# NSA compressed-branch scores on the Tensor Engine, with the matching drain on the Vector Engine and the bank count on the Scalar Engine

A Trainium2 kernel in raw Bass, reviewed for correctness before it was run.

## The reference

~~~python
import jax, jax.numpy as jnp
from jax import lax
import numpy as np
D_MODEL = 1024
BATCH = 1
SEQ = 256
DEPTH = 2
N_A_LAYERS = DEPTH // 2
N_B_LAYERS = DEPTH - N_A_LAYERS
DN_ALPHA = (2 * DEPTH) ** 0.25
DN_BETA = (8 * DEPTH) ** -0.25
LN_EPS = 1e-5
RMS_EPS = 1e-6
NEG_INF = -1e30
Q_BLOCK = 128
NSA_HEADS = 16
NSA_KV_GROUPS = 4
NSA_GROUP_SIZE = NSA_HEADS // NSA_KV_GROUPS
NSA_HEAD_DIM = D_MODEL // NSA_HEADS
CMP_LEN = 32
CMP_STRIDE = 16
CMP_HIDDEN = 2 * NSA_HEAD_DIM
SEL_BLOCK = 64
SEL_TOPN = 16
FORCE_BONUS = 1e4
WINDOW = 512
NSA_Q_COLS = NSA_HEADS * NSA_HEAD_DIM
NSA_KV_COLS = NSA_KV_GROUPS * NSA_HEAD_DIM
NSA_IN_COLS = NSA_Q_COLS + 6 * NSA_KV_COLS + 3 * NSA_HEADS
MLA_HEADS = 16
MLA_NOPE = 64
MLA_ROPE = 32
MLA_V = 64
MLA_Q_LORA = 768
MLA_KV_LORA = 256
ROPE_THETA = 10000.0
PEER_HEADS = 8
PEER_NKEYS = 128
PEER_EXPERTS = PEER_NKEYS * PEER_NKEYS
PEER_QDIM = 256
PEER_HALF = PEER_QDIM // 2
PEER_TOPK = 16
PEER_CHUNK = 128
kernel_name = "yoco_nsa_mla_peer_deepnorm"
def layer_norm(x, g, b):
    xf = x.astype(jnp.float32)
    mu = xf.mean(-1, keepdims=True)
    var = jnp.square(xf - mu).mean(-1, keepdims=True)
    y = (xf - mu) * lax.rsqrt(var + LN_EPS)
    return (y * g.astype(jnp.float32) + b.astype(jnp.float32)).astype(x.dtype)
def rms_norm(x, g):
    xf = x.astype(jnp.float32)
    y = xf * lax.rsqrt(jnp.square(xf).mean(-1, keepdims=True) + RMS_EPS)
    return (y * g.astype(jnp.float32)).astype(x.dtype)
def masked_softmax(s, mask, axis=-1):
    s = jnp.where(mask, s.astype(jnp.float32), NEG_INF)
    p = jax.nn.softmax(s, axis=axis)
    return jnp.where(mask, p, 0.0)
def alibi_slopes(n):
    return jnp.asarray([2.0 ** (-8.0 * (h + 1) / n) for h in range(n)], jnp.float32)
def rope_cos_sin(seq, dim):
    inv = 1.0 / (ROPE_THETA ** (jnp.arange(0, dim, 2, dtype=jnp.float32) / dim))
    ang = jnp.arange(seq, dtype=jnp.float32)[:, None] * inv[None, :]
    return jnp.cos(ang), jnp.sin(ang)
def apply_rope(x, cos, sin):
    shp = (cos.shape[0],) + (1,) * (x.ndim - 3) + (cos.shape[1],)
    c, s = cos.reshape(shp), sin.reshape(shp)
    xf = x.astype(jnp.float32)
    x1, x2 = jnp.split(xf, 2, axis=-1)
    return jnp.concatenate([x1 * c - x2 * s, x2 * c + x1 * s], axis=-1).astype(x.dtype)
def cmp_to_sel_matrix(n_cmp, n_sel):
    start = np.arange(n_cmp)[:, None] * CMP_STRIDE
    bstart = np.arange(n_sel)[None, :] * SEL_BLOCK
    ov = np.clip(np.minimum(start + CMP_LEN, bstart + SEL_BLOCK) - np.maximum(start, bstart), 0, None)
    return (ov / CMP_LEN).astype(np.float32)
def nsa_compress(k, w1, w2, pe):
    B, S, G, dh = k.shape
    chunks = k.reshape(B, S // CMP_STRIDE, CMP_STRIDE, G, dh)
    w1r = w1.reshape(2, CMP_STRIDE, dh, CMP_HIDDEN)
    p_first = jnp.einsum('bnlgd,ldh->bngh', chunks, w1r[0])
    p_second = jnp.einsum('bnlgd,ldh->bngh', chunks, w1r[1])
    pe_term = jnp.einsum('ld,ldh->h', pe, w1.reshape(CMP_LEN, dh, CMP_HIDDEN))
    h = jax.nn.gelu(p_first[:, :-1] + p_second[:, 1:] + pe_term)
    return jnp.einsum('bngh,hd->bngd', h, w2)
def nsa_mixer(x, w_in, ck_w1, ck_w2, ck_pe, cv_w1, cv_w2, cv_pe, w_out):
    B, S, _ = x.shape
    G, R, dh = NSA_KV_GROUPS, NSA_GROUP_SIZE, NSA_HEAD_DIM
    proj = x @ w_in
    splits = np.cumsum([NSA_Q_COLS] + [NSA_KV_COLS] * 6).tolist()
    q, kc, vc, ks, vs, kw, vw, gates = jnp.split(proj, splits, axis=-1)
    q = q.reshape(B, S, G, R, dh)
    kc, vc, ks, vs, kw, vw = [a.reshape(B, S, G, dh) for a in (kc, vc, ks, vs, kw, vw)]
    gates = jax.nn.sigmoid(gates.astype(jnp.float32)).reshape(B, S, G, R, 3)
    kc_cmp = nsa_compress(kc, ck_w1, ck_w2, ck_pe)
    vc_cmp = nsa_compress(vc, cv_w1, cv_w2, cv_pe)
    n_cmp = S // CMP_STRIDE - 1
    cmp_end = jnp.arange(n_cmp) * CMP_STRIDE + (CMP_LEN - 1)
    n_sel = S // SEL_BLOCK
    top_n = min(SEL_TOPN, n_sel)
    sel_map = jnp.asarray(cmp_to_sel_matrix(n_cmp, n_sel))
    ks_blocks = ks.reshape(B, n_sel, SEL_BLOCK, G, dh).transpose(0, 3, 1, 2, 4)
    vs_blocks = vs.reshape(B, n_sel, SEL_BLOCK, G, dh).transpose(0, 3, 1, 2, 4)
    kw_pad = jnp.pad(kw, ((0, 0), (WINDOW, 0), (0, 0), (0, 0)))
    vw_pad = jnp.pad(vw, ((0, 0), (WINDOW, 0), (0, 0), (0, 0)))
    slopes = alibi_slopes(NSA_HEADS).reshape(G, R)
    scale = dh ** -0.5
    n_qb = S // Q_BLOCK
    def block_fn(i):
        b = i // n_qb
        q0 = (i % n_qb) * Q_BLOCK
        t = q0 + jnp.arange(Q_BLOCK)
        qb = lax.dynamic_slice(q, (b, q0, 0, 0, 0), (1, Q_BLOCK, G, R, dh))[0]
        gb = lax.dynamic_slice(gates, (b, q0, 0, 0, 0), (1, Q_BLOCK, G, R, 3))[0]
        kcb, vcb = kc_cmp[b], vc_cmp[b]
        dist_c = t[:, None] - cmp_end[None, :]
        s_c = jnp.einsum('tgrd,ngd->grtn', qb, kcb).astype(jnp.float32) * scale \
            - slopes[:, :, None, None] * dist_c.astype(jnp.float32)
        p_c = masked_softmax(s_c, dist_c >= 0)
        o_c = jnp.einsum('grtn,ngd->tgrd', p_c.astype(vcb.dtype), vcb)
        imp = jnp.einsum('grtn,nj->gtj', p_c, sel_map)
        blk_t = t // SEL_BLOCK
        j = jnp.arange(n_sel)
        eligible = j[None, :] <= blk_t[:, None]
        forced = (j[None, :] == 0) | (j[None, :] == blk_t[:, None]) | (j[None, :] == blk_t[:, None] - 1)
        imp = jnp.where(eligible, imp + jnp.where(forced, FORCE_BONUS, 0.0), NEG_INF)
        _, sel_idx = lax.top_k(imp, top_n)
        k_g = jax.vmap(lambda kk, ii: kk[ii])(ks_blocks[b], sel_idx)
        v_g = jax.vmap(lambda vv, ii: vv[ii])(vs_blocks[b], sel_idx)
        pos_s = sel_idx[..., None] * SEL_BLOCK + jnp.arange(SEL_BLOCK)
        dist_s = (t[None, :, None, None] - pos_s)[:, None]
        s_s = jnp.einsum('tgrd,gtnld->grtnl', qb, k_g).astype(jnp.float32) * scale \
            - slopes[:, :, None, None, None] * dist_s.astype(jnp.float32)
        p_s = masked_softmax(s_s, dist_s >= 0, axis=(-2, -1))
        o_s = jnp.einsum('grtnl,gtnld->tgrd', p_s.astype(v_g.dtype), v_g)
        kwb = lax.dynamic_slice(kw_pad, (b, q0, 0, 0), (1, WINDOW + Q_BLOCK, G, dh))[0]
        vwb = lax.dynamic_slice(vw_pad, (b, q0, 0, 0), (1, WINDOW + Q_BLOCK, G, dh))[0]
        s_pos = q0 - WINDOW + jnp.arange(WINDOW + Q_BLOCK)
        dist_w = t[:, None] - s_pos[None, :]
        mask_w = (dist_w >= 0) & (dist_w < WINDOW) & (s_pos[None, :] >= 0)
        s_w = jnp.einsum('tgrd,sgd->grts', qb, kwb).astype(jnp.float32) * scale \
            - slopes[:, :, None, None] * dist_w.astype(jnp.float32)
        p_w = masked_softmax(s_w, mask_w)
        o_w = jnp.einsum('grts,sgd->tgrd', p_w.astype(vwb.dtype), vwb)
        o = gb[..., 0:1] * o_c + gb[..., 1:2] * o_s + gb[..., 2:3] * o_w
        return o.reshape(Q_BLOCK, NSA_Q_COLS).astype(q.dtype)
    out = lax.map(block_fn, jnp.arange(B * n_qb)).reshape(B, S, NSA_Q_COLS)
    return out @ w_out
def mla_shared_kv(x, w_dkv, kv_norm_g, w_kr, w_uk, w_uv, cos, sin):
    c_kv = rms_norm(x @ w_dkv, kv_norm_g)
    k_rope = apply_rope(x @ w_kr, cos, sin)
    k_nope = jnp.einsum('bsc,chd->bshd', c_kv, w_uk)
    v = jnp.einsum('bsc,chd->bshd', c_kv, w_uv)
    return k_nope, k_rope, v
def mla_mixer(x, w_dq, q_norm_g, w_uq, w_out, k_nope, k_rope, v, cos, sin):
    B, S, _ = x.shape
    H = MLA_HEADS
    q = jnp.einsum('bsc,chd->bshd', rms_norm(x @ w_dq, q_norm_g), w_uq)
    q_nope = q[..., :MLA_NOPE]
    q_rope = apply_rope(q[..., MLA_NOPE:], cos, sin)
    scale = (MLA_NOPE + MLA_ROPE) ** -0.5
    n_qb = S // Q_BLOCK
    kpos = jnp.arange(S)
    def block_fn(i):
        b = i // n_qb
        q0 = (i % n_qb) * Q_BLOCK
        t = q0 + jnp.arange(Q_BLOCK)
        qn = lax.dynamic_slice(q_nope, (b, q0, 0, 0), (1, Q_BLOCK, H, MLA_NOPE))[0]
        qr = lax.dynamic_slice(q_rope, (b, q0, 0, 0), (1, Q_BLOCK, H, MLA_ROPE))[0]
        s = (jnp.einsum('thd,shd->hts', qn, k_nope[b]) + jnp.einsum('thd,sd->hts', qr, k_rope[b])).astype(jnp.float32) * scale
        p = masked_softmax(s, kpos[None, :] <= t[:, None])
        vb = v[b]
        o = jnp.einsum('hts,shd->thd', p.astype(vb.dtype), vb)
        return o.reshape(Q_BLOCK, H * MLA_V)
    out = lax.map(block_fn, jnp.arange(B * n_qb)).reshape(B, S, H * MLA_V)
    return out @ w_out
def peer_ffn(x, w_q, subkeys, u, v):
    B, S, D = x.shape
    T, K = PEER_CHUNK, PEER_TOPK
    xt = x.reshape(-1, T, D)
    def chunk_fn(xc):
        q = (xc @ w_q).reshape(T, PEER_HEADS, 2, PEER_HALF)
        s = jnp.einsum('thcd,hckd->thck', q, subkeys).astype(jnp.float32)
        sv, si = lax.top_k(s, K)
        cand = sv[:, :, 0, :, None] + sv[:, :, 1, None, :]
        cidx = si[:, :, 0, :, None] * PEER_NKEYS + si[:, :, 1, None, :]
        cs, cp = lax.top_k(cand.reshape(T, PEER_HEADS, K * K), K)
        eidx = jnp.take_along_axis(cidx.reshape(T, PEER_HEADS, K * K), cp, axis=-1)
        g = jax.nn.softmax(cs, axis=-1)
        ue, ve = u[eidx], v[eidx]
        a = jax.nn.gelu(jnp.einsum('td,thkd->thk', xc, ue).astype(jnp.float32))
        return jnp.einsum('thk,thkd->td', (g * a).astype(xc.dtype), ve)
    return lax.map(chunk_fn, xt).reshape(B, S, D)
def setup_inputs(seed: int = 0) -> dict:
    key = jax.random.key(seed)
    ks = iter(jax.random.split(key, 40))
    D = D_MODEL
    def nrm(shape, scale):
        return jax.random.normal(next(ks), shape, jnp.float32) * scale
    def gain(shape):
        return 1.0 + nrm(shape, 0.02)
    na, nb = N_A_LAYERS, N_B_LAYERS
    flat = CMP_LEN * NSA_HEAD_DIM
    return {
        "x": nrm((BATCH, SEQ, D), 1.0),
        "nsa_w_in": nrm((na, D, NSA_IN_COLS), D ** -0.5),
        "nsa_cmp_k_w1": nrm((na, flat, CMP_HIDDEN), flat ** -0.5),
        "nsa_cmp_k_w2": nrm((na, CMP_HIDDEN, NSA_HEAD_DIM), CMP_HIDDEN ** -0.5),
        "nsa_cmp_k_pe": nrm((na, CMP_LEN, NSA_HEAD_DIM), 0.1),
        "nsa_cmp_v_w1": nrm((na, flat, CMP_HIDDEN), flat ** -0.5),
        "nsa_cmp_v_w2": nrm((na, CMP_HIDDEN, NSA_HEAD_DIM), CMP_HIDDEN ** -0.5),
        "nsa_cmp_v_pe": nrm((na, CMP_LEN, NSA_HEAD_DIM), 0.1),
        "nsa_w_out": nrm((na, NSA_Q_COLS, D), DN_BETA * NSA_Q_COLS ** -0.5),
        "nsa_ln_g": gain((na, D)),
        "nsa_ln_b": nrm((na, D), 0.02),
        "mla_w_dkv": nrm((D, MLA_KV_LORA), D ** -0.5),
        "mla_kv_norm_g": gain((MLA_KV_LORA,)),
        "mla_w_kr": nrm((D, MLA_ROPE), D ** -0.5),
        "mla_w_uk": nrm((MLA_KV_LORA, MLA_HEADS, MLA_NOPE), MLA_KV_LORA ** -0.5),
        "mla_w_uv": nrm((MLA_KV_LORA, MLA_HEADS, MLA_V), MLA_KV_LORA ** -0.5),
        "mla_w_dq": nrm((nb, D, MLA_Q_LORA), D ** -0.5),
        "mla_q_norm_g": gain((nb, MLA_Q_LORA)),
        "mla_w_uq": nrm((nb, MLA_Q_LORA, MLA_HEADS, MLA_NOPE + MLA_ROPE), MLA_Q_LORA ** -0.5),
        "mla_w_out": nrm((nb, MLA_HEADS * MLA_V, D), DN_BETA * (MLA_HEADS * MLA_V) ** -0.5),
        "mla_ln_g": gain((nb, D)),
        "mla_ln_b": nrm((nb, D), 0.02),
        "peer_w_q": nrm((DEPTH, D, PEER_HEADS * PEER_QDIM), D ** -0.5),
        "peer_subkeys": nrm((DEPTH, PEER_HEADS, 2, PEER_NKEYS, PEER_HALF), PEER_HALF ** -0.5),
        "peer_u": nrm((DEPTH, PEER_EXPERTS, D), D ** -0.5),
        "peer_v": nrm((DEPTH, PEER_EXPERTS, D), DN_BETA),
        "peer_ln_g": gain((DEPTH, D)),
        "peer_ln_b": nrm((DEPTH, D), 0.02),
    }
def reference(x, nsa_w_in, nsa_cmp_k_w1, nsa_cmp_k_w2, nsa_cmp_k_pe, nsa_cmp_v_w1, nsa_cmp_v_w2,
              nsa_cmp_v_pe, nsa_w_out, nsa_ln_g, nsa_ln_b, mla_w_dkv, mla_kv_norm_g, mla_w_kr,
              mla_w_uk, mla_w_uv, mla_w_dq, mla_q_norm_g, mla_w_uq, mla_w_out, mla_ln_g, mla_ln_b,
              peer_w_q, peer_subkeys, peer_u, peer_v, peer_ln_g, peer_ln_b):
    S = x.shape[1]
    cos, sin = rope_cos_sin(S, MLA_ROPE)
    h = x
    k_nope = k_rope = v_shared = None
    for layer in range(DEPTH):
        if layer < N_A_LAYERS:
            a = layer
            mix = nsa_mixer(h, nsa_w_in[a], nsa_cmp_k_w1[a], nsa_cmp_k_w2[a], nsa_cmp_k_pe[a],
                            nsa_cmp_v_w1[a], nsa_cmp_v_w2[a], nsa_cmp_v_pe[a], nsa_w_out[a])
            h = layer_norm(DN_ALPHA * h + mix, nsa_ln_g[a], nsa_ln_b[a])
        else:
            if layer == N_A_LAYERS:
                k_nope, k_rope, v_shared = mla_shared_kv(h, mla_w_dkv, mla_kv_norm_g, mla_w_kr,
                                                         mla_w_uk, mla_w_uv, cos, sin)
            bi = layer - N_A_LAYERS
            mix = mla_mixer(h, mla_w_dq[bi], mla_q_norm_g[bi], mla_w_uq[bi], mla_w_out[bi],
                            k_nope, k_rope, v_shared, cos, sin)
            h = layer_norm(DN_ALPHA * h + mix, mla_ln_g[bi], mla_ln_b[bi])
        ffn = peer_ffn(h, peer_w_q[layer], peer_subkeys[layer], peer_u[layer], peer_v[layer])
        h = layer_norm(DN_ALPHA * h + ffn, peer_ln_g[layer], peer_ln_b[layer])
    return h
_drawn_inputs = setup_inputs
def setup_inputs(seed=0):
    import zlib
    import numpy as np
    out = dict(_drawn_inputs(seed))
    spreads = {}
    factors = {'nsa_cmp_k_pe': 4.221, 'mla_kv_norm_g': 7.425, 'mla_q_norm_g': 8.0}
    for name, (base, spread) in spreads.items():
        noise = np.random.default_rng([zlib.crc32(name.encode()), seed]).standard_normal(out[name].shape)
        drawn = base * np.exp(spread * noise) if base else spread * noise
        out[name] = __import__('jax').numpy.asarray(drawn.astype(out[name].dtype))
    for name, factor in factors.items():
        out[name] = (out[name] * factor).astype(out[name].dtype)
    return out
~~~

## The kernel before

This version failed with a data race:

~~~text
PsumBankConflict: PSUM bank conflict (core 0): PE WRITE(p_bank1) and the earlier PE WRITE(p_bank1) both use PSUM bank 5, partitions 0-31, and nothing orders them: the earlier instruction is PE instruction #234 and engine PE is only synchronized with PE instructions through #230. PSUM collision: two Tensor Engine matmuls from different row tiles (stationary operands at SBUF partitions 0 and 64, tiling mode 64x128) write the same PSUM bank quadrant (partitions 0-127 and 0-127) without ordering. The PE array runs different row tiles of one tiling mode concurrently; on trn2 this is NRT error 1004 (PSUM_COLLISION) at 4 or more fp32 columns per matmul and silently wrong sums at 1-2 columns. Order the two with a semaphore wait, or put them on different banks. (neuron-cc's scheduler fences such pairs, in a pass concourse does not run; Tile serializes the accesses to each PSUM bank.)
Prior Instruction I-813 :  PE Matmult out=[dt.float32@p_bank1_set+48:[[512, 128], [1, 16]]] in=[dt.float32@t_ring_set+9216:[[16384, 64], [1, 16]], dt.float32@t_ring_set+4864:[[16384, 64], [1, 128]]] start_tensor_calc=True stop_tensor_calc=True tile_size=(64, 128) tile_position=(0, 0) 
Current Instruction I-814 :  PE Matmult out=[dt.float32@p_bank1_set+64:[[512, 128], [1, 16]]] in=[dt.float32@t_ring_set+1057792:[[16384, 64], [1, 16]], dt.float32@t_ring_set+1052672:[[16384, 64], [1, 128]]] start_tensor_calc=True stop_tensor_calc=True tile_size=(64, 128) tile_position=(64, 0) 
~~~

Parts that the change does not touch are left out, as marked.

~~~python
import concourse.bass as bass
import numpy as np
from concourse import mybir
from concourse.alu_op_type import AluOpType as ALU
from contextlib import ExitStack
F32 = mybir.dt.float32
U32 = mybir.dt.uint32
ACT = mybir.ActivationFunctionType
AX = mybir.AxisListType
P = 128
D = 1024
KD = D // P
SEQ = 256
TILES = SEQ // P
HEADS = 16
HD = 64
GROUPS = 4
CMP_STRIDE = 16
CMP_LEN = 32
NCMP = SEQ // CMP_STRIDE
NSA_SCALE = HD ** -0.5
ROPE = 32
HALF = ROPE // 2
QK = HD + ROPE
KV_LORA = 256
Q_LORA = 768
MLA_SCALE = QK ** -0.5
PH = 8
TOPK = 16
NKEYS = 128
EXPERTS = NKEYS * NKEYS
ALPHA = 4.0 ** 0.25
LN_EPS = 1e-5
RMS_EPS = 1e-6
MASKED = -1.0e30
LOWEST = -3.0e38
RUN = [TOPK // (i + 1) for i in range(TOPK)]
RUN_AT = [sum(RUN[:i]) for i in range(TOPK)]
NCAND = sum(RUN)
SLOTS = 8
WSLOTS = 3
WCOLS = 4096
NSA_CHUNKS = [("kvc", 4096), ("ck1", 2048), ("cv1", 2048), ("ksw", 4096), ("q0", 4096), ("q1", 4096),
              ("vsw", 4096), ("gate", KD * 48), ("wo0", 4096), ("wo1", 4096)]
PEER_W = KD * 256 + 2 * NKEYS
PEER_CHUNKS = [(f"pq{c}", PEER_W) for c in range(PH)]
MLA_CHUNKS = [("dkv", KD * (KV_LORA + ROPE)), ("uk", 2048), ("uv", 2048), ("dq0", KD * 384), ("dq1", KD * 384),
              ("uq0", 3072), ("uq1", 3072), ("uq2", 3072), ("mo0", 4096), ("mo1", 4096)]
LAYERS = [NSA_CHUNKS + PEER_CHUNKS, MLA_CHUNKS + PEER_CHUNKS]
# ... lines 50 to 59 left out
CONST = {}
# ... lines 61 to 66 left out
NCONST = _at
class Banks:
    def __init__(self):
        self.n = 0
    def take(self):
        n = self.n
        self.n += 1
        return n % 3, n // 3
    def skip(self, k):
        self.n += k
def spread(ap, axis, n):
# ... lines 78 to 81 left out
def trunk_kernel(nc, x, xT, weights, consts, alibi, ln_params, experts0, experts1, out):
    ctx = ExitStack()
    with ctx:
        def sb(name, shape, dt=F32):
            return ctx.enter_context(nc.sbuf_tensor("t_" + name, shape, dt))
        def pb(name, shape):
            return ctx.enter_context(nc.psum_tensor("p_" + name, shape, F32))
        def sem(name):
            return ctx.enter_context(nc.semaphore(name))
# ... lines 91 to 100 left out
        S = sb("S", [P, 2, 2, 2 * P])
# ... lines 102 to 228 left out
        ITEMS = 2 * TILES * PH
        LN_LOAD = [0, 0, 1, 2, 3, 4, 5, 5]
        LN_ROW = [0, 2, 1, 2, 1, 3]
        NSA_UNITS = 2 * HEADS // 2
        MLA_UNITS = HEADS // 2
# ... lines 234 to 259 left out
        def _(pe):
# ... lines 261 to 267 left out
            def release(n=1):
                chunk_end.extend([((banks.n - 1) % 3, (banks.n - 1) // 3)] * n)
            def fill():
                b, use = banks.take()
                if use:
                    pe.wait_ge(bank_drained[b], use)
                return b, use
            def drained(b, use):
                pe.wait_ge(bank_drained[b], use + 1)
            def transposed_projection(w, cols, src, b, at, k_tiles, tokens):
                for k in range(k_tiles):
                    last = nc.tensor.matmul(bank[b][:, at:at + tokens.stop - tokens.start], w[:, k, cols],
                                            src[:, k, tokens], start=k == 0, stop=k == k_tiles - 1)
                return last
            def tile_transposes(src, n, width=P):
                uses = []
                for k in range(n):
# ... lines 285 to 288 left out
                    if k % 4 == 3 or k == n - 1:
                        last.then_inc(bank_filled[b], 1)
                return uses
            def natural(src, tokens, w, cols, k_tiles, n):
                b, use = fill()
                for k in range(k_tiles):
                    last = nc.tensor.matmul(bank[b][:, 0:n], src[:, k, tokens], w[:, k, cols], start=k == 0, stop=k == k_tiles - 1)
                last.then_inc(bank_filled[b], 1)
                return b, use
            def attention(first, units, key_blocks, q_of, k_of, v_of):
                lo = 2 * P - key_blocks * P
                T_use = {}
                def scores(u):
                    b, _ = fill()
                    for r in range(2):
                        last = nc.tensor.matmul(bank[b][:, r * 2 * P + lo:(r + 1) * 2 * P], q_of(u, r), k_of(u, r),
                                                start=True, stop=True)
                    last.then_inc(bank_filled[b], 1)
                def transposes(u):
                    b, use = fill()
                    T_use[u] = (b, use)
                    pe.wait_ge(probs_ready, first + u + 1)
                    for r in range(2):
                        for kb in range(key_blocks):
                            c = r * key_blocks + kb
                            last = nc.tensor.transpose(bank[b][:, c * P:(c + 1) * P],
                                                       probs[:, (first + u) % 2, r, lo + kb * P:lo + (kb + 1) * P], ident)
                    last.then_inc(bank_filled[b], 1)
                def values(u):
                    if u % 4 == 0 and (first + u) // 4:
# ... lines 319 to 343 left out
            def peer_scores(tiles, uses):
# ... lines 345 to 349 left out
                def query(c):
# ... lines 351 to 355 left out
                    for i in range(2):
                        last = transposed_projection(wq, slice(i * P, (i + 1) * P), hT, b, i * n, KD, slice(lo, hi))
                    last.then_inc(bank_filled[b], 1)
                def score(c):
                    b, _ = fill()
                    drained(*Q_use[c])
                    for i in range(2):
                        for j in range(len(tiles)):
                            at = (i * len(tiles) + j) * NKEYS
                            last = nc.tensor.matmul(bank[b][:, at:at + NKEYS], pqT[:, c % 2, i, j * P:(j + 1) * P],
                                                    W[c][:, KD * 256 + i * NKEYS:KD * 256 + (i + 1) * NKEYS], start=True, stop=True)
                    last.then_inc(bank_filled[b], 1)
                    release()
                return query, score
# ... lines 370 to 381 left out
            for v in range(2):
                b, use = fill()
                kvc_use.append((b, use))
                for i in range(2):
                    last = transposed_projection(w, slice((2 * v + i) * P, (2 * v + i + 1) * P), hT, b, i * SEQ, KD, both)
                last.then_inc(bank_filled[b], 1)
            release()
            hidden = []
            for v in range(2):
# ... lines 391 to 397 left out
                for l in range(16):
                    last = nc.tensor.matmul(bank[b][:, 0:GROUPS * (NCMP - 1)], w[:, l, :],
                                            rows[:, :, l // 8:l // 8 + NCMP - 1, l % 8], start=l == 0, stop=l == 15)
                last.then_inc(bank_filled[b], 1)
                release()
            w = chunk().rearrange("p (k n) -> p k n", k=KD)
            for n in range(2):
                b, _ = fill()
                for i in range(2):
                    last = transposed_projection(w, slice((2 * n + i) * P, (2 * n + i + 1) * P), hT, b, i * SEQ, KD, both)
                last.then_inc(bank_filled[b], 1)
            release()
            b, use = fill()
            drained(*hidden[0])
            for par in range(2):
                last = nc.tensor.matmul(bank[b][par * HD:(par + 1) * HD, 0:2 * NCMP], w2k,
                                        hk.rearrange("p (a e) n -> p e a n", e=2)[:, par, :, :], start=True, stop=True)
            last.then_inc(bank_filled[b], 1)
            b, use = fill()
            drained(*hidden[1])
            for g in range(GROUPS):
                last = nc.tensor.matmul(bank[b][:, g * HD:(g + 1) * HD], hv[:, g, :, :].rearrange("p j n -> p (j n)"), w2v,
                                        start=True, stop=True)
            last.then_inc(bank_filled[b], 1)
            for _ in range(2):
                w = chunk().rearrange("p (k n) -> p k n", k=KD)
                for n in range(2):
                    b, use = fill()
                    for i in range(2):
                        last = transposed_projection(w, slice((2 * n + i) * P, (2 * n + i + 1) * P), hT, b, i * SEQ, KD, both)
                    last.then_inc(bank_filled[b], 1)
                release()
            w = chunk().rearrange("p (k n) -> p k n", k=KD)
            for t in range(TILES):
                natural(hT, slice(t * P, (t + 1) * P), w, slice(0, 512), KD, 512)
            release()
            w = chunk()[:, 0:KD * 48].rearrange("p (k n) -> p k n", k=KD)
            for t in range(TILES):
                last_use = natural(hT, slice(t * P, (t + 1) * P), w, slice(0, 48), KD, 48)
            release()
            for back in range(3):
                n = banks.n - 1 - back
                pe.wait_ge(bank_drained[n % 3], n // 3 + 1)
            wo = []
            uses = []
            for t in range(TILES):
                tok = slice(t * P, (t + 1) * P)
                def head(hh):
                    g, r = hh // 4, hh % 4
                    return (g % 2) * HD, g // 2, r
                b, use = fill()
                for hh in range(HEADS):
                    p0, a, r = head(hh)
                    last = nc.tensor.matmul(bank[b][:, hh * NCMP:(hh + 1) * NCMP], qT[p0:p0 + HD, a * 4 + r, tok],
                                            kcT[p0:p0 + HD, a, :], start=True, stop=True)
                last.then_inc(bank_filled[b], 1)
                b, use = fill()
                pe.wait_ge(cmp_probs, t + 1)
                for g in range(GROUPS):
                    last = nc.tensor.transpose(bank[b][:, g * P:(g + 1) * P],
                                               pc[:, 4 * g:4 * g + 4, :].rearrange("p h n -> p (h n)"), ident)
                last.then_inc(bank_filled[b], 1)
                T_use = (b, use)
                for half in range(2):
                    b, use = fill()
                    if half == 0:
                        drained(*T_use)
                    for i in range(2):
                        g = 2 * half + i
                        last = nc.tensor.matmul(bank[b][:, i * 256:(i + 1) * 256], pcT[:, g, :],
                                                vblk[:, g, :, :].rearrange("p j d -> p (j d)"), start=True, stop=True)
                    last.then_inc(bank_filled[b], 1)
                def q_of(u, r):
                    p0, a, rr = head(2 * (u % 8) + r)
                    return qT[p0:p0 + HD, a * 4 + rr, tok]
                def k_of(u, r):
                    p0, a, _ = head(2 * (u % 8) + r)
                    return kswT[p0:p0 + HD, u // 8, a, 0:(t + 1) * P]
                def v_of(u, r, kb):
                    c = (u // 8) * 256 + (2 * (u % 8) + r) // 4 * HD
                    return vsw[:, kb, c:c + HD]
                attention(unit0("nsa", t), list(range(NSA_UNITS)), t + 1, q_of, k_of, v_of)
                pe.wait_ge(mixed_ready, t + 1)
                uses = tile_transposes(mixed, KD)
                if t == 0:
                    wo = [chunk().rearrange("p (k n) -> p k n", k=KD) for _ in range(2)]
                for use in uses:
                    drained(*use)
                for half in range(2):
                    natural(mixedT, slice(0, P), wo[half], slice(0, 512), KD, 512)
                if t == TILES - 1:
                    release(2)
            uses = []
            for t in range(TILES):
                uses += transpose_h(t, t + 1)
            peer_slices(range(TILES), uses, list(range(PH)))
            def mla_slices(t):
                tok = slice(t * P, (t + 1) * P)
                s0 = slice(0, P)
                def latent_keys():
                    for use in transpose_h(t, peer_ln(t)):
                        drained(*use)
                    w = chunk()[:, 0:KD * (KV_LORA + ROPE)].rearrange("p (k n) -> p k n", k=KD)
                    natural(hT, tok, w, slice(0, KV_LORA + ROPE), KD, KV_LORA + ROPE)
                    release()
                    b, use = fill()
                    pe.wait_ge(latent_ready, 2 * t + 1)
                    for k in range(2):
                        nc.tensor.transpose(bank[b][:, k * P:(k + 1) * P], ckv[:, k * P:(k + 1) * P], ident)
                    nc.tensor.transpose(bank[b][0:QK, 2 * P:3 * P], ropeT[:], ident).then_inc(bank_filled[b], 1)
                    drained(b, use)
                def keys_values():
                    w = chunk()[:, 0:2048].rearrange("p (k n) -> p k n", k=2)
                    for n in range(2):
                        b, _ = fill()
                        for i in range(4):
                            last = transposed_projection(w, slice((4 * n + i) * P, (4 * n + i + 1) * P), ckvT, b, i * P, 2, s0)
                        last.then_inc(bank_filled[b], 1)
                    release()
                    w = chunk()[:, 0:2048].rearrange("p (k n) -> p k n", k=2)
# ... lines 518 to 538 left out
                def attention_a():
                    pe.wait_ge(q_rotated, t + 1)
                    for n in range(4):
                        b, use = fill()
                        for i in range(4):
                            hh = 4 * n + i
                            last = nc.tensor.transpose(bank[b][0:QK, i * P:(i + 1) * P], q_nat[:, hh * QK:(hh + 1) * QK], ident)
                        last.then_inc(bank_filled[b], 1)
                    drained(b, use)
                    attention(unit0("mla", t), list(range(4)), t + 1, q_of, k_of, v_of)
# ... lines 549 to 586 left out
        def _(sp):
            sp.dma_start(hT[:], xT).then_inc(xT_loaded, 16)
            for n, (off, width) in enumerate(plan):
                if n >= WSLOTS:
                    b, use = chunk_end[n - WSLOTS]
                    sp.wait_ge(bank_filled[b], use + 1)
                src = weights[off:off + P * width].rearrange("(p w) -> p w", p=P)
                sp.dma_start(wring[:, n % WSLOTS, 0:width], src).then_inc(w_loaded[n % WSLOTS], 16)
            for t in range(TILES):
                sp.wait_ge(ln_done, peer_ln(2 + t))
# ... lines 597 to 599 left out
        def _(act):
            banks = Banks()
            def full():
                b, use = banks.take()
                act.wait_ge(bank_filled[b], use + 1)
                return b
            def drain(dst, n=512):
                b = full()
                nc.scalar.activation(dst, bank[b][:, 0:n], ACT.Copy).then_inc(bank_drained[b], 1)
            def load_ln(n):
                row = LN_ROW[n]
# ... lines 611 to 621 left out
            def drain_hT(t):
                for n in range(2):
                    b = full()
                    nc.scalar.activation(hT[:, 4 * n:4 * n + 4, t * P:(t + 1) * P],
                                         bank[b][:].rearrange("p (k t) -> p k t", k=4), ACT.Copy).then_inc(bank_drained[b], 1)
            def drain_mixedT():
                for n in range(2):
# ... lines 629 to 641 left out
            def peer_drains(tiles, part):
                n = len(tiles) * P
                def query(c):
                    b = full()
                    nc.scalar.activation(pqT[:, c % 2, :, 0:n], bank[b][:, 0:2 * n].rearrange("p (i t) -> p i t", i=2),
                                         ACT.Copy).then_inc(bank_drained[b], 1)
                def score(c):
                    b = full()
                    src = bank[b][:, 0:2 * n].rearrange("p (i j k) -> p j i k", i=2, j=len(tiles))
                    for j, t in enumerate(tiles):
                        last = nc.scalar.activation(keyscore[:, t, 2 * c:2 * c + 2, :], src[:, j, :, :], ACT.Copy)
                    last.then_inc(bank_drained[b], 1)
                query(part[0])
                for c in part:
# ... lines 656 to 658 left out
            act.dma_start(cst[:], consts).then_inc(const_loaded, 16)
            act.dma_start(h[:], x.rearrange("(t p) d -> p t d", p=P)).then_inc(x_loaded, 16)
            act.dma_start(bias, alibi).then_inc(alibi_loaded, 16)
            load_ln(0)
            for v in range(2):
                b = full()
                src = bank[b][:].rearrange("p (a u par) -> p a u par", a=2, par=2)
                dst = kc2[:, v, :, :].rearrange("p (a e) u -> p e a u", e=2)
                for e in range(2):
                    for par in range(2):
                        last = nc.scalar.activation(dst[par * HD:(par + 1) * HD, e, :, :],
                                                    src[e * HD:(e + 1) * HD, :, :, par], ACT.Copy)
                        if e + par == 2:
                            last.then_inc(bank_drained[b], 1)
            act.wait_ge(zeroed, 1)
            for v in range(2):
                b = full()
                nc.scalar.activation(pe_bias[:, v:v + 1], bank[b][:, 64:65], ACT.Copy).then_inc(pe_done, 1)
                act.wait_ge(pe_done, v + 1)
                src = bank[b][:, 0:GROUPS * (NCMP - 1)].rearrange("p (g n) -> p g n", g=GROUPS)
                for j in range(1 if v == 0 else 4):
                    dst = hk[:, :, 0:NCMP - 1] if v == 0 else hv[:, :, j, 0:NCMP - 1]
                    last = nc.scalar.activation(dst, src, ACT.Gelu_apprx_tanh, bias=pe_bias[:, v:v + 1])
                last.then_inc(bank_drained[b], 1)
            for br in range(2):
                drain(kswT[:, br, :, :].rearrange("p a t -> p (a t)"))
            drain(kcT.rearrange("p a n -> p (a n)"), 2 * NCMP)
            b = full()
            for j in range(4):
                q = slice(32 * j, 32 * j + 32)
                last = nc.scalar.activation(vblk[q, :, j, :], bank[b][q, 0:GROUPS * HD].rearrange("p (g d) -> p g d", g=GROUPS),
                                            ACT.Copy)
            last.then_inc(bank_drained[b], 1)
            for n in range(4):
                drain(qT[:, 2 * n:2 * n + 2, :].rearrange("p j t -> p (j t)"))
            for t in range(TILES):
                drain(vsw[:, t, :])
            for t in range(TILES):
                b = full()
                nc.scalar.activation(gates[:, t, :, :].rearrange("p b h -> p (b h)"), bank[b][:, 0:3 * HEADS], ACT.Exp,
                                     scale=-1.0).then_inc(bank_drained[b], 1)
            for t in range(TILES):
                banks.skip(4)
                act.wait_ge(cmp_ready, t + 1)
                nc.scalar.activation(sc_exp, sc_raw, ACT.Exp, scale=NSA_SCALE).then_inc(cmp_exp, 1)
                attention(unit0("nsa", t), range(NSA_UNITS), t + 1, NSA_SCALE, lambda u, r: (1 + u // 8, 2 * (u % 8) + r))
                drain_mixedT()
                banks.skip(2)
                layer_norm_root(t)
            for t in range(TILES):
                drain_hT(t)
            peer_drains(range(TILES), list(range(PH)))
            def gate_exps(item):
                act.wait_ge(gate_in_ready, item + 1)
                nc.scalar.activation(gate_e[:, item % 2, :], gate_in[:, item % 2, :], ACT.Exp,
                                     accum_out=gate_sum[:, item % 2:item % 2 + 1]).then_inc(gate_e_ready, 1)
            def mla_slices(t):
                def latent_keys():
                    drain_hT(t)
                    drain(ckv, KV_LORA + ROPE)
                    rms_root(2 * t + 1)
                    b = full()
                    for k in range(2):
                        nc.scalar.activation(ckvT[:, k, :], bank[b][:, k * P:(k + 1) * P], ACT.Copy, scale=kv_gain[:, k:k + 1])
                    nc.scalar.activation(kT[HD:QK, :, t * P:(t + 1) * P], spread(bank[b][HD:QK, 2 * P:3 * P], 1, HEADS),
                                         ACT.Copy).then_inc(bank_drained[b], 1)
                def keys_values():
                    for n in range(2):
                        b = full()
                        src = bank[b][:].rearrange("p (i s) -> p i s", i=4)
                        dst = kT[0:HD, 8 * n:8 * n + 8, t * P:(t + 1) * P].rearrange("p (i e) s -> p e i s", e=2)
                        for e in range(2):
                            last = nc.scalar.activation(dst[:, e, :, :], src[e * HD:(e + 1) * HD, :, :], ACT.Copy)
                        last.then_inc(bank_drained[b], 1)
                    for n in range(2):
                        drain(vM[:, t, n * 512:(n + 1) * 512])
                    for n in range(2):
                        drain(cq[:, n * 384:(n + 1) * 384], 384)
                    rms_root(2 * t + 2)
                    for n, w in ((0, 4), (1, 2)):
                        b = full()
                        for k in range(w):
                            last = nc.scalar.activation(cqT[:, 4 * n + k, :], bank[b][:, k * P:(k + 1) * P], ACT.Copy,
                                                        scale=q_gain[:, 4 * n + k:4 * n + k + 1])
                        last.then_inc(bank_drained[b], 1)
                def queries():
                    for n in range(3):
                        drain(q_nat[:, n * 512:(n + 1) * 512])
                def attention_a():
                    for n in range(4):
                        b = full()
                        nc.scalar.activation(mlaqT(t)[:, 4 * n:4 * n + 4, :].rearrange("p h t -> p (h t)"), bank[b][0:QK, :],
                                             ACT.Copy).then_inc(bank_drained[b], 1)
                    attention(unit0("mla", t), range(4), t + 1, MLA_SCALE, lambda u, r: (0, 2 * u + r))
                def attention_b():
# ... lines 754 to 780 left out
        def _(dve):
            banks = Banks()
            chain = [0]
            def link(ins):
                chain[0] += 1
                ins.then_inc(dve_chain, 1)
                dve.wait_ge(dve_chain, chain[0])
            def full():
                b, use = banks.take()
                dve.wait_ge(bank_filled[b], use + 1)
                return b, use
            def attention(first, units, key_blocks, scale, table_of, finish):
                lo = 2 * P - key_blocks * P
                def scores(u, place):
                    n = first + u
                    b, use = place
                    dve.wait_ge(bank_filled[b], use + 1)
                    for r in range(2):
                        last = nc.vector.tensor_tensor_reduce(
                            out=S[:, n % 2, r, lo:2 * P], in0=bank[b][:, r * 2 * P + lo:(r + 1) * 2 * P], in1=table_of(u, r)[:, lo:2 * P],
                            scale=1.0, scalar=LOWEST, op0=ALU.add, op1=ALU.max, accum_out=row_max[:, n % 2 * 2 + r:n % 2 * 2 + r + 1])
                    last.then_inc(bank_drained[b], 1)
                    dve.wait_ge(bank_drained[b], use + 1)
                    nc.vector.tensor_scalar(neg_max[:, n % 2 * 2:n % 2 * 2 + 2], row_max[:, n % 2 * 2:n % 2 * 2 + 2], -scale, None,
                                            ALU.mult).then_inc(scores_ready, 1)
                def drain_T(u):
                    b, use = full()
                    w = 2 * key_blocks * P
                    nc.vector.tensor_copy(probsT[:, (first + u) % 2, 0:2 * key_blocks, :].rearrange("p b t -> p (b t)"),
                                          bank[b][:, 0:w]).then_inc(bank_drained[b], 1)
                scores(units[0], banks.take())
                for u in units:
# ... lines 813 to 818 left out
            def layer_norm(e, t, halves):
# ... lines 820 to 822 left out
                for half in range(2):
                    src, before, after = halves(half)
                    before()
                    sl = slice(half * 512, (half + 1) * 512)
                    ins = nc.vector.scalar_tensor_tensor(out=y[:, sl], in0=y[:, sl], scalar=ALPHA, in1=src, op0=ALU.mult, op1=ALU.add)
                    after(ins)
                for half in range(2):
                    ins = nc.vector.bn_stats(stat[:, half, :], y[:, half * 512:(half + 1) * 512])
                link(ins)
                link(nc.vector.bn_aggr(moments, stat))
                nc.vector.tensor_scalar(rstd, moments[:, 1:2], LN_EPS, None, ALU.add).then_inc(var_ready, 1)
                dve.wait_ge(std_ready, e + 1)
                link(nc.vector.reciprocal(rstd, std))
                link(nc.vector.tensor_scalar(y, y, moments[:, 0:1], rstd, ALU.subtract, ALU.mult))
                dve.wait_ge(ln_loaded, 16 * (LN_LOAD[e] + 1))
                link(nc.vector.tensor_tensor(y, y, lnp[:, 0, :], ALU.mult))
                nc.vector.tensor_tensor(y, y, lnp[:, 1, :], ALU.add).then_inc(ln_done, 1)
            def bank_halves():
                def halves(half):
                    b, use = banks.take()
                    def before():
                        dve.wait_ge(bank_filled[b], use + 1)
                    def after(ins):
                        ins.then_inc(bank_drained[b], 1)
                        dve.wait_ge(bank_drained[b], use + 1)
                    return bank[b][:], before, after
                return halves
            def acc_halves(phase):
                def halves(half):
                    def before():
                        dve.wait_ge(slot_free, SLOTS + (phase + 1) * PH * TOPK)
                    def after(ins):
                        if half:
                            ins.then_inc(acc_read, 1)
                            dve.wait_ge(acc_read, phase + 1)
                    return acc[:, half * 512:(half + 1) * 512], before, after
                return halves
            dve.wait_ge(const_loaded, 16)
            banks.skip(14)
            for t in range(TILES):
                b, use = banks.take()
                dve.wait_ge(bank_drained[b], use + 1)
                g = gates[:, t, :, :]
                link(nc.vector.tensor_scalar(g, g, 1.0, None, ALU.add))
            dve.wait_ge(alibi_loaded, 16)
            for t in range(TILES):
                b, use = full()
                src = bank[b][:, 0:HEADS * NCMP].rearrange("p (h n) -> p h n", h=HEADS)
                nc.vector.tensor_tensor(sc_raw, src, cmp_bias[:, t, :, :], ALU.add).then_inc(bank_drained[b], 1)
                dve.wait_ge(bank_drained[b], use + 1)
                link(nc.vector.reduce_max(cmp_max, sc_raw, AX.X))
                nc.vector.tensor_tensor(sc_raw, sc_raw, spread(cmp_max, 2, NCMP), ALU.subtract).then_inc(cmp_ready, 1)
                dve.wait_ge(cmp_exp, t + 1)
                nc.vector.reduce_sum(row_sum[:, 0, :], sc_exp, AX.X)
                if t == 0:
                    dve.wait_ge(zeroed, 1)
                nc.vector.tensor_tensor(pc[:, :, 0:NCMP], sc_exp, spread(cmp_mask[:, t, :], 1, HEADS), ALU.mult).then_inc(cmp_probs, 1)
                b, use = full()
                nc.vector.tensor_copy(pcT.rearrange("p g t -> p (g t)"), bank[b][:]).then_inc(bank_drained[b], 1)
                def coefficients(br, hs):
                    link(nc.vector.tensor_tensor(denom[:, br, hs], gates[:, t, br, hs], row_sum[:, br, hs], ALU.mult))
                    link(nc.vector.reciprocal(coef[:, br, hs], denom[:, br, hs]))
                coefficients(0, slice(0, HEADS))
                mix = mixed.rearrange("p (h d) -> p h d", h=HEADS)
                for half in range(2):
                    b, use = full()
                    hs = slice(8 * half, 8 * half + 8)
                    nc.vector.tensor_tensor(mix[:, hs, :], bank[b][:].rearrange("p (h d) -> p h d", h=8),
                                            spread(coef[:, 0, hs], 2, HD), ALU.mult).then_inc(bank_drained[b], 1)
                def finish(u):
                    n = (unit0("nsa", t) + u) // 4 + 1
                    br, hs = 1 + u // 8, slice(8 * (u // 4 % 2), 8 * (u // 4 % 2) + 8)
                    dve.wait_ge(heads_filled, n)
                    coefficients(br, hs)
                    out8 = heads_out[:].rearrange("p (h d) -> p h d", h=8)
                    tmp = onehot[:].rearrange("p a b -> p (a b)")[:, 0:512].rearrange("p (h d) -> p h d", h=8)
                    nc.vector.tensor_tensor(tmp, out8, spread(coef[:, br, hs], 2, HD), ALU.mult).then_inc(heads_drained, 1)
                    dve.wait_ge(heads_drained, n)
                    ins = nc.vector.tensor_tensor(mix[:, hs, :], mix[:, hs, :], tmp, ALU.add)
                    if u == NSA_UNITS - 1:
                        ins.then_inc(mixed_ready, 1)
                    else:
                        link(ins)
                attention(unit0("nsa", t), list(range(NSA_UNITS)), t + 1, NSA_SCALE,
                          lambda u, r: bias[:, 2 * (u % 8) + r, :], finish)
                banks.skip(2)
                layer_norm(t, t, bank_halves())
            banks.skip(2 * TILES)
            scored = {}
            def peer_banks(tiles, part):
                banks.skip(1)
                for c in part:
                    if c != part[-1]:
                        banks.skip(1)
                    for t in tiles:
                        scored[t, c] = (banks.n % 3, banks.n // 3)
                    banks.skip(1)
            peer_banks(range(TILES), list(range(PH)))
            def top_k(item):
                phase, head = divmod(item, PH)
                t = phase % TILES
                b, use = scored[t, head]
                dve.wait_ge(bank_drained[b], use + 1)
                for c in range(2):
                    s = keyscore[:, t, 2 * head + c, :]
# ... lines 928 to 951 left out
            def stream(item):
# ... lines 953 to 957 left out
                with dve.Fori(0, TOPK // SLOTS, 1) as i:
                    for k in range(SLOTS + 1):
                        if k < SLOTS:
                            dve.wait_ge(gathered[k], i * 16 + 16 * (item * TOPK // SLOTS + 1))
                            u_row = ring[:, k, 0:D]
                            nc.vector.tensor_tensor_reduce(out=u_row, in0=u_row, in1=xdup[:], scale=1.0, scalar=0.0, op0=ALU.mult,
                                                           op1=ALU.add, accum_out=dots[:, k:k + 1]).then_inc(dot_ready, 1)
                        if k:
                            j = k - 1
# ... lines 967 to 970 left out
            def rms(n, data, width):
                link(nc.vector.tensor_tensor_reduce(out=rope_tmp[:, 0:width], in0=data, in1=data, scale=1.0, scalar=0.0,
                                                    op0=ALU.mult, op1=ALU.add, accum_out=rms_r))
                nc.vector.tensor_scalar(rms_in, rms_r, 1.0 / width, RMS_EPS, ALU.mult, ALU.add).then_inc(rms_ready, 1)
                dve.wait_ge(rms_std_ready, n)
                link(nc.vector.reciprocal(rms_r, rms_std))
                link(nc.vector.tensor_scalar(data, data, rms_r, None, ALU.mult))
            def mla_slices(t):
# ... lines 979 to 986 left out
                def latent_keys():
                    banks.skip(2)
                    b, use = banks.take()
                    dve.wait_ge(bank_drained[b], use + 1)
                    rms(2 * t + 1, ckv[:, 0:KV_LORA], KV_LORA)
                    rotate(ckv[:, KV_LORA:KV_LORA + HALF], ckv[:, KV_LORA + HALF:KV_LORA + ROPE], ropeT[:, HD:HD + HALF],
                           ropeT[:, HD + HALF:QK], [kr_tmp[:, i, :] for i in range(4)], cos, sin).then_inc(latent_ready, 1)
                    banks.skip(1)
                def keys_values():
                    banks.skip(4)
                    for _ in range(2):
                        b, use = banks.take()
                        dve.wait_ge(bank_drained[b], use + 1)
                    rms(2 * t + 2, cq, Q_LORA)
                    dve.sem_inc(latent_ready, 1)
                    banks.skip(2)
                def queries():
                    for _ in range(3):
                        b, use = banks.take()
                        dve.wait_ge(bank_drained[b], use + 1)
                    q3 = q_nat.rearrange("p (h e) -> p h e", h=HEADS)
                    x1, x2 = q3[:, :, HD:HD + HALF], q3[:, :, HD + HALF:QK]
                    tmp = [rope_tmp[:, i * 256:(i + 1) * 256].rearrange("p (h k) -> p h k", h=HEADS) for i in range(4)]
                    rotate(x1, x2, x1, x2, tmp, spread(cos, 1, HEADS), spread(sin, 1, HEADS)).then_inc(q_rotated, 1)
                def finish(u):
                    n = (unit0("mla", t) + u) // 4 + 1
# ... lines 1013 to 1113 left out
def kernel(**inputs):
# ... lines 1115 to 1118 left out
    args = [nc.dram_tensor(k, v.shape, mybir.dt.from_np(v.dtype), kind="ExternalInput").ap() for k, v in arrays.items()]
    out = nc.dram_tensor("out", (SEQ, D), F32, kind="ExternalOutput").ap()
# ... lines 1121 to 1124 left out
~~~

## The change

The compressed-attention scores of the sixteen NSA heads are split by the SBUF half that holds their group. Heads of even groups (partitions 0–63) fill one PSUM bank and heads of odd groups (partitions 64–127) fill the next, so each bank receives matmuls from a single row tile. The Vector Engine drains each bank with its own biased add, scattering the eight heads into their places in `sc_raw`. The Scalar Engine skips five banks per token tile instead of four, to keep the three rotations in step.

~~~diff
--- before.py
+++ after.py
@@ -444,14 +444,15 @@
                 tok = slice(t * P, (t + 1) * P)
                 def head(hh):
                     g, r = hh // 4, hh % 4
                     return (g % 2) * HD, g // 2, r
-                b, use = fill()
-                for hh in range(HEADS):
-                    p0, a, r = head(hh)
-                    last = nc.tensor.matmul(bank[b][:, hh * NCMP:(hh + 1) * NCMP], qT[p0:p0 + HD, a * 4 + r, tok],
-                                            kcT[p0:p0 + HD, a, :], start=True, stop=True)
-                last.then_inc(bank_filled[b], 1)
+                for e in range(2):
+                    b, use = fill()
+                    for j in range(8):
+                        p0 = e * HD
+                        last = nc.tensor.matmul(bank[b][:, j * NCMP:(j + 1) * NCMP], qT[p0:p0 + HD, j, tok],
+                                                kcT[p0:p0 + HD, j // 4, :], start=True, stop=True)
+                    last.then_inc(bank_filled[b], 1)
                 b, use = fill()
                 pe.wait_ge(cmp_probs, t + 1)
                 for g in range(GROUPS):
                     last = nc.tensor.transpose(bank[b][:, g * P:(g + 1) * P],
@@ -697,9 +698,9 @@
                 b = full()
                 nc.scalar.activation(gates[:, t, :, :].rearrange("p b h -> p (b h)"), bank[b][:, 0:3 * HEADS], ACT.Exp,
                                      scale=-1.0).then_inc(bank_drained[b], 1)
             for t in range(TILES):
-                banks.skip(4)
+                banks.skip(5)
                 act.wait_ge(cmp_ready, t + 1)
                 nc.scalar.activation(sc_exp, sc_raw, ACT.Exp, scale=NSA_SCALE).then_inc(cmp_exp, 1)
                 attention(unit0("nsa", t), range(NSA_UNITS), t + 1, NSA_SCALE, lambda u, r: (1 + u // 8, 2 * (u % 8) + r))
                 drain_mixedT()
@@ -865,11 +866,14 @@
                 g = gates[:, t, :, :]
                 link(nc.vector.tensor_scalar(g, g, 1.0, None, ALU.add))
             dve.wait_ge(alibi_loaded, 16)
             for t in range(TILES):
-                b, use = full()
-                src = bank[b][:, 0:HEADS * NCMP].rearrange("p (h n) -> p h n", h=HEADS)
-                nc.vector.tensor_tensor(sc_raw, src, cmp_bias[:, t, :, :], ALU.add).then_inc(bank_drained[b], 1)
+                for e in range(2):
+                    b, use = full()
+                    src = bank[b][:, 0:8 * NCMP].rearrange("p (a x) -> p a x", a=2)
+                    dst = sc_raw.rearrange("p (a e r) n -> p e a (r n)", e=2, r=4)[:, e, :, :]
+                    add = cmp_bias[:, t, :, :].rearrange("p (a e r) n -> p e a (r n)", e=2, r=4)[:, e, :, :]
+                    nc.vector.tensor_tensor(dst, src, add, ALU.add).then_inc(bank_drained[b], 1)
                 dve.wait_ge(bank_drained[b], use + 1)
                 link(nc.vector.reduce_max(cmp_max, sc_raw, AX.X))
                 nc.vector.tensor_tensor(sc_raw, sc_raw, spread(cmp_max, 2, NCMP), ALU.subtract).then_inc(cmp_ready, 1)
                 dve.wait_ge(cmp_exp, t + 1)
~~~

## The check

The check is the build for the chip, then a run in the instruction-level simulator with its race detector on. The run must end, and the outputs must be finite and agree with the reference within bounds. The ways it can end:

A. it passes
B. a data race: two accesses to the same memory (SBUF, PSUM or DRAM) that nothing orders, a PSUM bank conflict among them
C. a semaphore race: a wait that different increments can meet, or an increment or clear that is not ordered with a wait and can change what the wait sees
D. deadlock or hang: instructions wait on each other for ever, whether the build finds the cycle, the simulator stops, or the run times out
E. NaN or inf turns up in an output or on the way
F. wrong values: finite, but they differ from the reference by more than the check allows
G. a read of memory that was never written or still holds another tile's data, or an access out of bounds
H. the build refuses the kernel: no space, an operand or instruction that the hardware rules do not allow, or a check of the builder such as low-precision accumulation
I. the chip stops the program with an error

## The review, before the run

**Reported conflict.** The tool placed it between the fourth and fifth score matmuls: heads 0–3 have `p0` = 0, head 4 has `p0` = 64, and all wrote one bank. Now `p0 = e * HD` is constant inside each `fill()`, so one bank sees one row tile. Four same-tile matmuls in a row had drawn no complaint.

**Bank rotation.** Before the NSA loop the PE takes 2 (kvc) + 2 (hidden) + 2 (ksw) + 1 + 1 + 4 (q) + 2 (vsw) + 2 (gate) = 16 banks.
- For `t` = 0, `e` = 0 is use 16 (bank 1, matching the report), `e` = 1 is use 17 (bank 2), the transposes are use 18, and the halves are uses 19 and 20.
- Use 19 returns to bank 1 and waits for `bank_drained[1] >= 6`. The `e` = 0 add, which drains use 5 of that bank, supplies the sixth increment.
- Per tile the PE takes 2 + 1 + 2 = 5. The Vector Engine calls `full()` 2 + 1 + 2 times, and the Scalar Engine does `banks.skip(5)`.
- Later positions (`chunk_end`, `scored`) come from `banks.n`, so they move together. No visible code uses an absolute bank number after this point.

**Fill and drain counts.** Each new fill has one `last.then_inc(bank_filled[b], 1)`. Each drain has one `.then_inc(bank_drained[b], 1)`. No count is doubled or lost.

**Deadlock at `t` = 1.** The three fills reuse the banks of the second mixed transpose, `wo` half 0 and `wo` half 1. `drain_mixedT` empties the first, and `layer_norm(t, ...)` empties the other two before the Vector Engine reaches tile 1. That layer norm needs nothing from the PE's tile 1.

**Vector Engine read after write.** Only the `e` = 1 add is waited on (`dve.wait_ge(bank_drained[b], use + 1)`), while `reduce_max` reads all of `sc_raw`. The detector's message counts synchronization "through" an instruction number on an engine, so the later wait also covers the `e` = 0 add. The attention scores and `bn_stats` use the same idiom.

**The two adds against each other.** `e` = 0 writes columns 0–63 and 128–191, and `e` = 1 writes the rest, so they are disjoint. Interleaved unsynchronized writes of this kind already exist in the `kc2` drain. At tile 1, overwriting `sc_raw` is ordered after the Scalar Engine's read by `dve.wait_ge(cmp_exp, t + 1)`.

**Index mapping.** A head is hh = 8a + 4e + r. The old code used `qT` slot `a * 4 + r` and `kcT` slot a; the new code uses j and `j // 4`, which are the same. The view `"p (a e r) n -> p e a (r n)"` places (a, r) at 8a + 4e + r. Bank columns are 64a + 16r + n, viewed as [P, 2, 64]. All three operands are [P, 2, 64] with two free dimensions. The merge of r and n is legal if heads are 16 elements apart.

**PSUM bits and reads.** Every score matmul has `start=True, stop=True` on its own columns, so clearing bits loses nothing. Only the 128 written columns are read.

**Other 64-row matmuls.** In `attention`, heads 2(u%8) and 2(u%8)+1 share a group and hence one `p0`; successive units use different banks, with drains between reuses. The `kcT` projection writes column halves from full-height weights and lies before the old stop. MLA keys use 96 rows from partition 0.

**Numerics.** The same products and bias adds are done as before. Fully masked rows still give exp(0) and are then zeroed by `cmp_mask`.

**Least trusted place.** The earlier run stopped at the first compressed scores, so that run tells nothing about what follows: the NSA attention on two-heads-per-128-partition layouts, the MLA key drain, and host packing that is not shown. Visible MLA counts agree on Scalar and Vector: 4 banks for latent keys, 8 for keys and values, 3 for queries.

Chances: A 0.73, B 0.09, C 0.02, D 0.03, E 0.02, F 0.07, G 0.02, H 0.02, I 0.00.

Forecast: A.

## The result

The version passed the check.

## Why

**The bank conflict.** The failed run's message names a write at `p_bank1_set+48` and one at `p_bank1_set+64`. The old code wrote head `hh` at column `hh * NCMP` with `NCMP` = 16, so these are heads 3 and 4. Head 3 is in group 0 (`p0` = 0) and head 4 in group 1 (`p0` = 64), which are two row tiles in one bank.

The new loop fixes `p0 = e * HD` for all eight matmuls between a `fill()` and its `then_inc`. The row tile now changes only when the bank changes. At `t` = 0, `e` = 0 takes position 16 (bank 1) and `e` = 1 takes position 17 (bank 2). This is the second remedy the message offers: "put them on different banks". One `fill()` hoisted above the `e` loop would have put both row tiles back into one bank.

**Reuse of the banks.** Position 19, the first `pcT` product half, returns to bank 1. Its `pe.wait_ge(bank_drained[b], use)` needs 6. The five earlier uses supply 5, and the `e` = 0 add supplies the sixth.

**Operands of the scores.** Before the loop the Tensor Engine waits for the last three positions: 13 needs 5 on bank 1, 14 needs 5 on bank 2, and 15 needs 6 on bank 0. These sum to 16, so every earlier drain, including those of `qT` and `kcT`, is counted.

**Three rotations.** Per tile the Tensor Engine fills 2 + 1 + 2 = 5 banks before `attention`. The Vector Engine calls `full()` the same number of times, and the Scalar Engine has `banks.skip(5)`. Had the skip stayed at 4, the Scalar Engine's later `full()` calls would have named a position too early by one in tile 0 and by two in tile 1, if nothing in the omitted code corrected it. That variant was not run.

**Head order.** Score column block `j` of half `e` is head 8·(j // 4) + 4·e + j % 4. The view `"p (a e r) n -> p e a (r n)"` applies that order to both `sc_raw` and `cmp_bias`. A straight copy to head 8·e + j would have given heads 4–7 the scores of heads 8–11. The result would be finite but wrong (not run).

**Reading `sc_raw`.** `reduce_max` reads what both adds wrote, but only the `e` = 1 add is waited for explicitly, at `t` = 0 through `bank_drained[2]` reaching 6. The adds write disjoint columns. The detector accepted the pair, so for it the later wait covers the earlier add. Waiting for the `e` = 0 add alone would have left the `e` = 1 columns unordered.

**What decides, and what does not.** The two runs differ only by this diff. The first stopped at the conflict and the second passed, so the regrouping removed the conflict and the counts agree to the end. The first run did not reach most of the later kernel, so the pass is the first evidence shown for NSA attention, PEER and MLA. It does not show how close any output came to its bound. The omitted lines can be judged only through the pass.

## On a chip

By the Trainium skill's PSUM page, the collision measured between matmuls from different row tiles is one within a bank and quadrant, and the new score loop keeps the two row tiles in different banks; that remains an argument, since no chip run is shown. The simulator pass also leaves open real timing.

## The review in hindsight

The forecast was right. The deciding step was counting positions on all three engines: 16 banks before the loop, matching the bank in the earlier report, then 2 + 1 + 2 per tile against `banks.skip(5)`. Together with the constant `p0` inside each fill, this closed both the old conflict and one likely new fault, a rotation out of step.

The head mapping, hh = 8a + 4e + r, was worked out for `qT`, `kcT`, `sc_raw` and `cmp_bias` alike, which closed a wrong head order in the changed lines. The review also rightly named the code beyond the earlier stop as least trusted.

One step was thinner than the rest. That the wait on the `e` = 1 add also covers the `e` = 0 add was inferred from the wording of a message about the Tensor Engine, backed by similar idioms elsewhere. The pass bears it out for the simulator. The operands also deserved a line: the three waits before the loop, which cover all 16 drains, order `qT` and `kcT` before the scores, and the review did not cite them.

## What to carry to other kernels

When matmuls of one tiling mode with stationary operands at different start partitions share a PSUM bank quadrant, group them so that each bank sees one row tile between drains, or order them with a wait or an explicit drain. When such a split adds a bank use, recount the position on every engine that walks the same rotation, those that only skip included. When a split changes the order of heads within a bank, derive the head index from the bank column and check every operand of the drain against it.
